# A change to a kernel

A Trainium2 kernel in raw Bass. Each change is traced through the code before it is run; then its result is given, and at the end why.

## The inputs

From the reference program:

~~~python
D_MODEL = 1024
BATCH = 1
SEQ = 256
DEPTH = 2
PLE_DIM = 256
ROPE_THETA = 500000.0
NORM_EPS = 1e-6
Q_BLOCK = 128
DA_HEADS = 4
DA_DQK = 64
DA_DV = 2 * DA_DQK
DA_ROT = DA_DQK // 4
SSD_HEADS = 8
SSD_HEADDIM = 64
SSD_DINNER = SSD_HEADS * SSD_HEADDIM
SSD_GROUPS = 2
SSD_DSTATE = 128
SSD_CONV = 4
SSD_CHUNK = 128
SSD_CONV_DIM = SSD_DINNER + 2 * SSD_GROUPS * SSD_DSTATE
GLA_HEADS = 4
GLA_DK = 64
GLA_DV = 128
GLA_GATE_RANK = 16
GLA_GATE_NORMALIZER = 16.0
GLA_CHUNK = 64
DA_WIDTH = DA_HEADS * DA_DV
GLA_WIDTH = GLA_HEADS * GLA_DV
MIX_WIDTH = DA_WIDTH + SSD_DINNER + GLA_WIDTH
D_FF = -(-8 * D_MODEL // (3 * 256)) * 256
IN_SIZES = (
    DA_HEADS * 2 * DA_DQK,
    DA_HEADS * 2 * DA_DQK,
    DA_WIDTH,
    SSD_DINNER,
    SSD_CONV_DIM,
    SSD_HEADS,
    GLA_HEADS * GLA_DK,
    GLA_HEADS * GLA_DK,
    GLA_WIDTH,
    GLA_WIDTH,
    GLA_GATE_RANK,
)
IN_COLS = sum(IN_SIZES)
IN_SPLITS = tuple(int(v) for v in np.cumsum(IN_SIZES)[:-1])
DEPTH_2 = 1
def setup_inputs(seed=0):
    out = dict(first_inputs(seed))
    for name, value in second_inputs(seed + 1).items():
        if name != "x":
            out[name + "_2"] = value
    return out
def setup_inputs(seed=0):
    import zlib
    import numpy as np
    out = dict(_drawn_inputs(seed))
    spreads = {}
    factors = {'da_q_norm': 3.383,
     'da_k_norm': 4.221,
     'da_lambda_q1': 2.843,
     'da_sub_norm': 3.709,
     'ssd_norm': 2.718,
     'gla_b_gate': 5.251,
     'gla_norm': 3.696,
     'norm1_g_2': 3.499,
     'hg_lower_bounds_2': 3.283,
     'hg_norm_g_2': 5.91,
     'conv_b_2': 3.985,
     'lru_b_r_2': 8.0,
     'lru_b_i_2': 7.051,
     'norm2_g_2': 3.295,
     'b_group_2': 4.441,
     'b_router_2': 5.323,
     'final_g_2': 2.818}
    for name, (base, spread) in spreads.items():
        noise = np.random.default_rng([zlib.crc32(name.encode()), seed]).standard_normal(out[name].shape)
        drawn = base * np.exp(spread * noise) if base else spread * noise
        out[name] = __import__('jax').numpy.asarray(drawn.astype(out[name].dtype))
    for name, factor in factors.items():
        out[name] = (out[name] * factor).astype(out[name].dtype)
    return out
~~~

## The kernel

This version passes the check below. Parts that the changes do not touch are left out, as marked.

~~~python
import math
from contextlib import ExitStack
import concourse.bass as bass
from concourse import mybir
import numpy as np
F32 = mybir.dt.float32
I32 = mybir.dt.int32
U32 = mybir.dt.uint32
ACT = mybir.ActivationFunctionType
ALU = mybir.AluOpType
AX = mybir.AxisListType
P = 128
D = 1024
KD = D // P
SEQ = 256
NT = SEQ // P
DEPTH = 2
EPS = 1e-6
SLOT = 4096
NB = 3
NPS = 8
# ... lines 22 to 30 left out
NM = 16
NTOK = NM + SEQ
HG_H = 4
LB = 8
NG, EPG = 4, 8
NE = NG * EPG
DE = 512
KE = DE // P
SL = 32
TILE_COLS = NT * SL
SLOTS2 = 2 * TILE_COLS
SLOTS4 = 4 * TILE_COLS
# ... lines 43 to 48 stand in the diff
LOAD_AT = {load: i for i, load in enumerate(LOAD_ORDER)}
LEVELS = [64, 32, 16, 8, 4, 2, 1]
# ... lines 51 to 70 left out
def number_tiles():
    first, n = {}, 0
    for name, count in [("cp", 1)]:
        first[name] = n
# ... lines 75 to 86 left out
        first[name] = n
        n += count
    return first, n
TILE, N_TILES = number_tiles()
# ... lines 91 to 133 left out
def rows(out, w, k_chunks, last_tile=None):
# ... lines 135 to 162 left out
def program(nc, d, out):
# ... lines 164 to 174 left out
    for c, (parts, _) in enumerate(LOADS):
        filled[c % NB] += 16 * len(parts)
        full_at.append(filled[c % NB])
    with ExitStack() as ctx:
# ... lines 179 to 181 left out
        def sem(name):
            if name not in sems:
                sems[name] = ctx.enter_context(nc.semaphore(name))
            return sems[name]
        ring = sb("weights", [P, NB, SLOT])
# ... lines 187 to 190 left out
        xn = sb("xn", [P, NT, D])
# ... lines 192 to 200 left out
        ident = sb("ident", [P, P])
# ... lines 202 to 218 left out
        st1 = sb("st1", [P, 64])
        st2 = sb("st2", [P, 64])
# ... lines 221 to 227 left out
        psum = [ctx.enter_context(nc.psum_tensor(f"bank{i}", [P, 512], F32)) for i in range(NPS)]
# ... lines 229 to 267 left out
        mflat = mix[:, :, :].rearrange("p a b -> p (a b)")
# ... lines 269 to 299 left out
        G = c.take(HG_H, SEQ)
        ke0 = c.take(HG_H, P)
        acc = c.take(NT, HG_H, P)
        S = c.take(2, HG_H, P)
# ... lines 304 to 308 left out
        ra = c.take(KD, NTOK)
        iu = c.take(KD, NTOK)
        th = c.take(KD, NTOK)
# ... lines 312 to 317 left out
        ket = heads(spare[:, 3072:3584])
        kem = heads(spare[:, 3584:4096])
        gel = spare[:, 0:2048].rearrange("p (a b) -> p a b", a=KD)
# ... lines 321 to 333 left out
        yE = c.take(D)
        pickw = c.take(2, NT, SL)
        pickT = c.take(P)
        pick = c.take(NT, 4 * SL)
        assert c.at <= 22400 - SLOT
        hidE = bc[:, NBC2:NBC2 + DE]
# ... lines 340 to 345 stand in the diff
        logits = bc[:, NBC2 + DE + 128:NBC2 + DE + 200].rearrange("p (t e) -> p t e", t=NT)
        place = s8[:, 28:30, :].rearrange("p a b -> p (a b)")[:, 0:SL]
        order = s8[:, 27, :]
        masked = s8[:, 6:8, :]
        first, second = s8[:, 8:10, :], s8[:, 10:12, :]
        group = s8[:, 12:14, 0:NG]
        penalty = s8[:, 12:14, NG:2 * NG]
        best_at = s8[:, 12:14, 2 * NG:2 * NG + 8].bitcast(U32)
        small = s8[:, 14:16, :]
        moe_bank = [psum[(i + N_TILES - 2) % NPS] for i in range(NPS)]
        ring_slots = [ring[:, (N_LOADS - NB + q) % NB, :] for q in range(NB)]
        expert_slot = [extra_slot[:, :], early_slot, ring_slots[0], *[arena_slots[:, i, :] for i in range(4)], ring_slots[1], ring_slots[2], turned_rows[:, 0:SLOT]]
# ... lines 358 to 361 left out
        def bc2v(name):
            o, n = BC2[name]
            return bc[:, o:o + n]
# ... lines 365 to 369 left out
            def next(self, name, by=1):
                self.seen[name] = self.seen.get(name, 0) + by
                return self.seen[name]
        def psum_full(tile):
            return sem(f"psum_full{tile % NPS}")
        def psum_free(tile):
            return sem(f"psum_free{tile % NPS}")
# ... lines 377 to 422 left out
        def _(sp):
# ... lines 424 to 426 left out
            wsrc = [wg, wg, wu, wu, wd, wd]
            def expert_load(at, c6, pair):
                if isinstance(pair, int):
                    v = wsrc[c6][2 * pair + c6 % 2]
                else:
                    v = wsrc[c6][bass.ds(pair * 2 + c6 % 2, 1)].rearrange("e p n -> (e p) n")
                sp.dma_start(expert_slot[at], v).then_inc(sem(f"expert_chunk{at}"), 16)
# ... lines 434 to 439 stand in the diff
            sp.dma_start(h[:, 1, :], d["x"][0, P:SEQ, :]).then_inc(sem("x_loaded1"), 16)
            sp.dma_start(slot(0, 4, 512, 2048), q_weights[:, 4:8, :]).then_inc(chunk_full(0), 16)
            for ch, (parts, _) in enumerate(LOADS):
# ... lines 443 to 452 left out
                for off, k, nn, src, *part in parts:
                    dst = slot(ch, k, nn, off)
                    if part:
                        dst = dst[:, :, part[0][0]:part[0][1]]
                    sp.dma_start(dst, src).then_inc(sem(f"chunk_full{ch % NB}"), 16)
            def chunk_used(n, c6):
                if c6 < 2:
                    sp.wait_ge(sem("gate_full"), n + 1)
                elif c6 < 4:
                    sp.wait_ge(sem("up_full"), n + 1)
                else:
                    sp.wait_ge(sem("y_full"), n * 2 + 2)
            def ring_free(q):
# ... lines 466 to 468 left out
                else:
                    sp.wait_ge(psum_full(at), fills(at))
            sp.wait_ge(psum_full(TILE["u7", 4] + 3), fills(TILE["u7", 4] + 3))
# ... lines 472 to 474 left out
            sp.wait_ge(sem("merged_ready"), 4)
            for i in range(3, 7):
                load(i)
            for i in range(7, 9):
                ring_free(i - 6)
# ... lines 480 to 494 stand in the diff
                sp.wait_ge(sem("y_full"), 2 * PAIRS)
                with sp.Fori(1, n_passes) as turn:
                    with sp.Fori(0, PAIRS) as i:
                        n = turn * PAIRS + i
                        for c6 in range(6):
                            if c6 % 2 == 0:
                                chunk_used(n - 1, c6)
                            expert_load(c6, c6, i)
# ... lines 503 to 509 stand in the diff
        def _(g):
            n = Counts()
            g.memset(ident[:, :], 0.0).then_inc(sem("g_zero"), 1)
# ... lines 513 to 537 left out
                g.tensor_tensor(st2[:, at:at + cols], st1[:, at:at + cols], mhalf[:, 0:cols], ALU.pow).then_inc(sem("power_done"), 1)
# ... lines 539 to 568 left out
        def _(pe):
# ... lines 570 to 656 left out
            for layer in range(DEPTH):
# ... lines 658 to 942 left out
                def down(j, name, first, last):
                    pairs = 2 if j < DOWN_CHUNKS - 1 else KF // 2 - 2 * j
                    return seven(T("dn"), name, hid_blocks(2 * j, pairs), lambda s_: hsum[:, j % 2, s_], down_blocks(ch + j, pairs),
                                 lambda s_: wsum[:, (FFN_CHUNKS + j) % 2, s_, 0:512 * pairs].rearrange("p (a n) -> p a n", a=pairs), first, last)
# ... lines 947 to 1162 left out
                    tile = TILE["wo2"] + 2 * t + half
# ... lines 1164 to 1250 left out
            def gather_two(two, part, first_bank, before):
                pe.wait_ge(sem("pick_ready"), two + 2)
                if before:
                    for half in range(2):
                        pe.wait_ge(sem(f"y_ready{half}"), before)
                for q in range(2):
                    for c2 in range(2):
                        o = P * (4 * part + 2 * q + c2)
                        for t in range(NT):
                            ins = mm(places(moe_bank[first_bank + q], SLOTS4 * c2, 4, t), xn[:, t, o:o + P], pick[:, t, :], start=True, stop=True)
                    ins.then_inc(sem("xs_full"), 1)
# ... lines 1262 to 1282 stand in the diff
                        pe.wait_ge(sem("xs_ready"), all_ready)
# ... lines 1284 to 1310 stand in the diff
                    ins = nc.tensor.transpose(moe_bank[0][:, P * m:P * m + P], hidE[:, P * m:P * m + P], ident[:, :])
                ins.then_inc(sem("hidT_full"), 1)
# ... lines 1313 to 1322 stand in the diff
                return [landed(n, 4 + e).rearrange("p (k n) -> p k n", k=KE) for e in range(2)]
            def rows_down(n):
                w = down_weights(n)
                for half in range(2):
                    for k in range(KE):
                        ins = down(n, w, half, k)
                    ins.then_inc(sem("y_full"), 1)
            def up(n):
                if n:
                    pe.wait_ge(sem("hidT_ready"), n)
                if n > 1:
                    pe.wait_ge(sem("pickT_ready"), n - 1)
                if n in (0, PAIRS - 1):
# ... lines 1336 to 1344 stand in the diff
                    gather_two(n // 2 + 1 if n % 2 == 0 else (n + 1) // 2, n % 2, 2, n + 1)
                elif n == PAIRS - 4:
                    gather(FIRST_GATHERS, n + 1)
            up(0)
            pe.wait_ge(sem("passes_ready"), 1)
            n_passes = pe.value_load(passes[0:1, 0:1], min_val=1, max_val=MAX_PASSES)
# ... lines 1351 to 1374 stand in the diff
                gather(n + 1 + FIRST_GATHERS - PAIRS, n)
                pe.wait_ge(sem("hidT_ready"), n)
                pe.wait_ge(sem("pickT_ready"), n)
                expand(n, 0, 0, n * 2 + 1, n * 2 + 2).then_inc(sem("gate_full"), 1)
                expand(n, 2, 1, n * 2 + 1, n * 2 + 2).then_inc(sem("up_full"), 1)
                hidden_turned(n)
                sum_up(n - 1, False)
                picks_turned(n)
                pe.wait_ge(sem("hidT_ready"), n + 1)
# ... lines 1384 to 1388 left out
            pe.wait_ge(sem("pickT_ready"), n_passes * PAIRS)
            for half in range(2):
# ... lines 1391 to 1398 stand in the diff
            n = Counts()
            def copy(dst, tile, src, func=ACT.Copy, **kw):
                act.wait_ge(psum_full(tile), fills(tile))
                act.activation(dst, src, func, **kw).then_inc(psum_free(tile), 1)
# ... lines 1403 to 1442 left out
                    act.dma_start(bc2v("fin"), d["final_g_2"].partition_broadcast(P)).then_inc(sem("late_rows_loaded"), 16)
                elif c == 3:
                    act.dma_start(bc2v("brt"), d["b_router_2"][0].rearrange("g e -> (g e)").partition_broadcast(P)).then_inc(sem("late_rows_loaded"), 16)
            for layer in range(DEPTH):
# ... lines 1447 to 1552 left out
                for t, half in ((0, 0), (0, 1), (1, 1), (1, 0)):
                    act.wait_ge(sem("gate_in"), n.next("gate_in"))
                    dst = sg[:, t, 512 * half:512 * half + 512]
                    act.activation(dst, dst, ACT.Sigmoid).then_inc(sem("gate_sig"), 1)
                if layer == DEPTH - 1:
                    act.wait_ge(sem("act_input_ready"), n.next("act_input_ready"))
# ... lines 1559 to 1568 left out
            def level_exp(i):
# ... lines 1570 to 1572 left out
                act.activation(wlev[i % 2], wlev[i % 2], ACT.Exp, scale=-1.0).then_inc(sem("w_ready"), 1)
            def copy_lx(i):
                for j in range(2):
                    tile = TILE["lx", i] + j
                    copy(lx[:, 2 * i + j, CONV - 1:], tile, psum[tile % NPS][:, 0:NTOK])
            def copy_unit(u):
                dst, func = ((ly, ACT.Copy), (ga, ACT.Sigmoid), (gb, ACT.Sigmoid))[u // 4]
                copy_pair(dst[:, 2 * (u % 4):2 * (u % 4) + 2, :], TILE["unit", u], func)
            act.wait_ge(sem("f_ready"), n.next("f_ready"))
# ... lines 1582 to 1590 stand in the diff
                copy_lx(i)
# ... lines 1592 to 1594 left out
            act.activation(wlev[1], G, ACT.Exp).then_inc(sem("qexp_done"), 1)
# ... lines 1596 to 1608 left out
            for name, dst, o in (("lr_r", ra, CP2["br"]), ("lr_i", iu, CP2["bi"])):
# ... lines 1610 to 1623 stand in the diff
                act.wait_ge(psum_full(tile), fills(tile))
                act.activation(unit_p1[c], psum[tile % NPS][:, 0:256], ACT.Copy).then_inc(sem("unit_p1_copied"), 1)
            def unit_sigmoid(c):
                dst = (ga[:, 4:8, :], gb[:, 0:4, :], gb[:, 4:8, :])[c]
                act.wait_ge(sem("unit_ready"), n.next("unit_ready"))
                act.activation(dst, dst, ACT.Sigmoid).then_inc(sem("unit_gates"), 1)
# ... lines 1630 to 1634 left out
            for t in range(NT):
                for half in range(2):
# ... lines 1637 to 1644 stand in the diff
                    act.wait_ge(sem("hid_ready"), n)
# ... lines 1646 to 1663 stand in the diff
            TT, TS, STT = nc.vector.tensor_tensor, nc.vector.tensor_scalar, nc.vector.scalar_tensor_tensor
            def bank(tile):
                return psum[tile % NPS]
            def rsqrt(cols, width):
                TS(st1[:, 0:cols], st1[:, 0:cols], 1.0 / width, EPS, ALU.mult, ALU.add).then_inc(sem("power_asked"), 1)
                v.wait_ge(sem("power_done"), n.next("power_done"))
            def sum_squares(t):
                nc.vector.tensor_tensor_reduce(out=xn[:, t, :], in0=h[:, t, :], in1=h[:, t, :], scale=1.0, scalar=0.0,
                                               op0=ALU.mult, op1=ALU.add, accum_out=st1[:, t:t + 1]).then_inc(sem("dve_step"), 1)
# ... lines 1673 to 1675 left out
                v.wait_ge(sem("power_done"), n.next("power_done"))
# ... lines 1677 to 1685 left out
            def add_part(tile, t, half):
                k = tile + 2 * t + half
                dst = h[:, t, 512 * half:512 * half + 512]
                v.wait_ge(psum_full(k), fills(k))
                TT(dst, dst, bank(k)[:, :], ALU.add).then_inc(psum_free(k), 1)
                v.wait_ge(psum_free(k), fills(k))
            def step():
                v.wait_ge(sem("dve_step"), n.next("dve_step"))
            class Seven:
# ... lines 1695 to 1698 left out
                def landed(self, name):
                    k = self.tile(name)
                    v.wait_ge(psum_full(k), fills(k))
                    return bank(k)[:, :]
# ... lines 1703 to 1746 left out
            def squares(t, half, begin):
# ... lines 1748 to 1791 left out
            for layer in range(DEPTH):
# ... lines 1793 to 1836 left out
                    v.wait_ge(sem("power_done"), n.next("power_done"))
# ... lines 1838 to 1873 left out
                def scores_in(t):
                    o = P * t
                    for hp in range(2):
                        for comp in range(2):
# ... lines 1878 to 1881 left out
                            dst = sc[t][:, 2 * i:2 * i + 2, :]
# ... lines 1883 to 2240 left out
                            v.wait_ge(sem("power_done"), n.next("power_done"))
                            TS(hmeta[0:NM, :], hmeta[0:NM, :], st2[0:NM, 2:3], None, ALU.mult).then_inc(sem("meta_ready"), 1)
                            TT(s8[:, 16, 0:4], cp2[:, 8:12], cp2[:, 12:16], ALU.subtract).then_inc(sem("act_input_ready"), 1)
                            v.wait_ge(sem("act_input_ready"), n.next("act_input_ready"))
# ... lines 2245 to 2351 left out
            for hh in range(HG_H):
                nc.vector.tensor_tensor_scan(Gm[:, hh, :], ones[:, 0:NM], fT[:, hh, 0:NM], 0.0, ALU.mult, ALU.add).then_inc(sem("dve_step"), 1)
# ... lines 2354 to 2366 stand in the diff
            v.wait_ge(sem("dve_step"), n.next("dve_step"))
            TT(ket, ket, kT[:, :, NM:NM + P], ALU.mult).then_inc(sem("ke_ready"), 1)
# ... lines 2369 to 2489 left out
            TT(gel, gel, ly, ALU.mult).then_inc(sem("act_input_ready"), 1)
            v.wait_ge(sem("act_input_ready"), n.next("act_input_ready"))
            v.wait_ge(sem("lam_ln"), n.next("lam_ln"))
            lam8 = s8[:, 21, 0:8]
            TS(lam8, cp2[:, 72:80], -1.0, 0.0, ALU.mult, ALU.max).then_inc(sem("dve_step"), 1)
            v.wait_ge(sem("dve_step"), n.next("dve_step"))
            TT(lam8, lam8, s8[:, 20, 0:8], ALU.add).then_inc(sem("dve_step"), 1)
            v.wait_ge(sem("dve_step"), n.next("dve_step"))
            TS(lam8, lam8, -8.0, None, ALU.mult).then_inc(sem("dve_step"), 1)
            v.wait_ge(sem("dve_step"), n.next("dve_step"))
# ... lines 2500 to 2519 stand in the diff
            for m in range(KD):
                nc.vector.tensor_tensor_scan(th[:, m, :], ra[:, m, :], xc[:, m, :], 0.0, ALU.mult, ALU.add).then_inc(sem("dve_step"), 1)
                v.wait_ge(sem("dve_step"), n.next("dve_step"))
            unit_results(0, ga[:, 4:8, :], unit_done)
            STT(th[:, :, NM:], th[:, :, NM:], 0.5, ly, ALU.mult, ALU.mult).then_inc(sem("lru_ready"), 1)
# ... lines 2525 to 2550 left out
            def rows_merged(t):
# ... lines 2552 to 2558 left out
                if t:
                    parts = ((0, 0), (1, 0), (0, 1), (1, 1))
                else:
                    parts = ((0, 0), (0, 1), (1, 0), (1, 1))
                for part, half in parts:
                    ins = merged_part(part, half)
# ... lines 2565 to 2576 stand in the diff
                v.wait_ge(psum_full(k), fills(k))
                STT(logits[:, t, :], bank(k)[:, 0:NG + NE], st2[:, t:t + 1], bc[:, BC2["bg"][0]:BC2["bg"][0] + NG + NE],
                    ALU.mult, ALU.add).then_inc(psum_free(k), 1)
                v.wait_ge(psum_free(k), fills(k))
                gl, sm = logits[:, t, 0:NG], small[:, t, :]
                nc.vector.reduce_max(sm[:, 0:1], gl, axis=AX.X).then_inc(sem("dve_step"), 1)
                v.wait_ge(sem("dve_step"), n.next("dve_step"))
                STT(group[:, t, :], gl, sm[:, 0:1], order[:, 0:NG], ALU.is_equal, ALU.mult).then_inc(sem("dve_step"), 1)
# ... lines 2585 to 2621 left out
            v.sem_inc(psum_free(RANK_TILE[1]), 1)
            v.sem_inc(sem("rank_shifted"), 1)
            v.sem_inc(sem("pick_ready"), 1)
            cnt, np_ = s8[:, 19, 0:1], s8[:, 20, 0:1]
            def gates():
# ... lines 2627 to 2634 stand in the diff
                STT(total, small[:, :, 8 + NG], 1.0, total, ALU.add, ALU.mult).then_inc(sem("dve_step"), 1)
# ... lines 2636 to 2638 left out
                TT(w2, w1, small[:, :, 8 + NG], ALU.mult).then_inc(sem("dve_step"), 1)
                v.wait_ge(sem("dve_step"), n.next("dve_step"))
                for t in range(NT):
                    TS(gate[:, t, :], first[:, t, :], small[:, t, 17:18], None, ALU.mult).then_inc(sem("dve_step"), 1)
# ... lines 2643 to 2662 left out
            def pick_weights(i, n, before):
                if before is not None:
                    v.wait_ge(sem("pickT_full"), before)
                for t in range(NT):
                    for e in range(2):
                        r_ = rank[:, t, bass.ds(i * 2 + e, 1)]
                        g_ = gate[:, t, bass.ds(i * 2 + e, 1)]
                        ins = TS(pickw[:, e, t, :], place, r_, g_, ALU.is_equal, ALU.mult)
                ins.then_inc(sem("pickw_ready"), 1)
            def rows_in(n):
                for q in range(2):
                    v.wait_ge(sem("xs_full"), n * 2 + q + 1)
                    TT(xsE[1][:, 4 * q:4 * q + 4, 0:SLOTS2], moe_bank[2 + q][:, 0:4 * SLOTS2].rearrange("p (k n) -> p k n", k=4),
                       g2c[:, 4 * q:4 * q + 4].unsqueeze(2).to_broadcast([P, 4, SLOTS2]), ALU.mult).then_inc(sem("xs_ready"), 1)
            def rows_in_two(two, part, first_bank):
                for q in range(2):
                    v.wait_ge(sem("xs_full"), 4 * two + 2 * part + q + 3)
                    k = 4 * part + 2 * q
                    TT(xsE[two % 2][:, k:k + 2, 0:SLOTS4], moe_bank[first_bank + q][:, 0:2 * SLOTS4].rearrange("p (k n) -> p k n", k=2),
                       g2c[:, k:k + 2].unsqueeze(2).to_broadcast([P, 2, SLOTS4]), ALU.mult).then_inc(sem("xs_ready"), 1)
            def hidden(n):
                v.wait_ge(sem("sil_ready"), n + 1)
# ... lines 2685 to 2698 stand in the diff
            pick_rows(1, 4, 2)
            gates()
            pick_weights(0, 0, None)
            v.wait_ge(sem("count_full"), 1)
            nc.vector.reduce_max(cnt, bank(RANK_TILE[0])[:, 0:2 * NE], axis=AX.X).then_inc(sem("dve_step"), 1)
# ... lines 2704 to 2706 left out
            hidden(0)
            rows_in_two(0, 0, 2)
# ... lines 2709 to 2715 stand in the diff
                picks_back(i)
# ... lines 2717 to 2719 left out
                    rows_in(PAIRS - 1)
# ... lines 2721 to 2728 stand in the diff
                    with v.Fori(0, PAIRS) as i:
                        n_ = turn * PAIRS + i
                        v.wait_ge(sem("rank_shifted"), turn + 1)
                        pick_rows(i, 2, n_ * 2)
                        pick_weights(i, n_, n_)
                        rows_in(n_)
                        hidden(n_)
# ... lines 2736 to 2757 stand in the diff
        'w_ffn_down', 'ple_w_proj', 'ple_w_gate', 'meta_tokens_2', 'norm1_g_2', 'w_in_2', 'hg_lower_bounds_2',
# ... lines 2759 to 2776 left out
~~~

## The check

Each version is built for the chip and then run in the instruction-level simulator with its race detector on. The run must end, and the outputs must be finite and agree with the reference within bounds. A version can fail by a data race, a semaphore race, a deadlock, NaN or inf, wrong values, a read of memory that it has not written, or a refusal by the build. The simulator fills memory that was never written with NaN and refuses most reads of bytes that still belong to an earlier tile.

## Change 1, to the kernel above

~~~diff
--- before.py
+++ after.py
@@ -43,6 +43,8 @@
 PAIRS = NE // 2
 NXS = 10
 MAX_PASSES = P // SL
+FIRST_PARTS = 4
+RESIDUAL_AT = 10
 FIRST_GATHERS = 2 + PAIRS // 2 - 1
 LOAD_ORDER = ([(0, c6) for c6 in range(4)] + [load for n in range(1, PAIRS) for load in [(n, c6) for c6 in range(4)] + [(n - 1, 4), (n - 1, 5)]]
               + [(PAIRS - 1, 4), (PAIRS - 1, 5)])
@@ -340,6 +342,8 @@
         silE = mflat[:, 512:1024]
         hidT = mflat[:, 0:512].rearrange("p (k n) -> p k n", k=KE)
         xsE = [v.rearrange("p (k n) -> p k n", k=KD) for v in (mflat[:, 1024:3072], rows_late[:, :])]
+        last_hidT = mflat[:, 1024:1536].rearrange("p (k n) -> p k n", k=KE)
+        late_pickT = mflat[:, 1536:1536 + P]
         gate = bc[:, NBC2 + DE:NBC2 + DE + 64].rearrange("p (t n) -> p t n", t=NT)
         rank = bc[:, NBC2 + DE + 64:NBC2 + DE + 128].rearrange("p (t n) -> p t n", t=NT)
         chosen = s8[:, 22:24, :]
@@ -434,6 +438,16 @@
             def load(i):
                 n, c6 = LOAD_ORDER[i]
                 expert_load(i % NXS, c6, n)
+            def first_refill(part):
+                if part < FIRST_PARTS - 1:
+                    sp.wait_ge(sem("first_gate_parts"), part + 1)
+                else:
+                    sp.wait_ge(sem("gate_full"), 1)
+                width = SLOT // FIRST_PARTS
+                for i in (NXS, NXS + 1):
+                    n, c6 = LOAD_ORDER[i]
+                    sp.dma_start(expert_slot[i % NXS][:, width * part:width * part + width],
+                                 wsrc[c6][2 * n + c6 % 2][:, width * part:width * part + width]).then_inc(sem(f"expert_chunk{i % NXS}"), 16)
             q_weights = LOADS[0][0][0][3]
             sp.dma_start(h[:, 0, :], d["x"][0, 0:P, :]).then_inc(sem("x_loaded0"), 16)
             sp.dma_start(slot(0, 4, 512), q_weights[:, 0:4, :]).then_inc(sem("first_part_full"), 16)
@@ -480,15 +494,24 @@
                 load(i)
             sp.wait_ge(psum_full(ROUTE_TILE[1]), fills(ROUTE_TILE[1]))
             load(9)
-            for i in range(NXS, 6 * PAIRS - 2):
+            for part in range(FIRST_PARTS):
+                first_refill(part)
+            for i in range(NXS + 2, 6 * PAIRS - 8):
                 chunk_used(*LOAD_ORDER[i - NXS])
                 load(i)
-            for e in range(2):
-                chunk_used(*LOAD_ORDER[6 * PAIRS - 2 + e - NXS])
-            for k in range(KE):
+            def in_parts(n, c6, parts, landed):
                 for e in range(2):
-                    i = 6 * PAIRS - 2 + e
-                    sp.dma_start(expert_slot[i % NXS][:, D * k:D * k + D], wsrc[4 + e][NE - 2 + e][:, D * k:D * k + D]).then_inc(sem(f"last_down{k}"), 16)
+                    chunk_used(*LOAD_ORDER[LOAD_AT[n, c6 + e] - NXS])
+                width = SLOT // parts
+                for part in range(parts):
+                    for e in range(2):
+                        at = LOAD_AT[n, c6 + e] % NXS
+                        sp.dma_start(expert_slot[at][:, width * part:width * part + width],
+                                     wsrc[c6 + e][2 * n + e][:, width * part:width * part + width]).then_inc(sem(landed(part, at)), 16)
+            in_parts(PAIRS - 1, 0, 2, lambda part, at: f"expert_chunk{at}" if part else "late_gate")
+            in_parts(PAIRS - 1, 2, 2, lambda part, at: f"expert_chunk{at}" if part else "late_up")
+            in_parts(PAIRS - 2, 4, KE, lambda part, at: f"late_down{part}")
+            in_parts(PAIRS - 1, 4, KE, lambda part, at: f"last_down{part}")
             sp.wait_ge(sem("passes_ready"), 1)
             n_passes = sp.value_load(passes[0:1, 0:1], min_val=1, max_val=MAX_PASSES)
             with sp.If(n_passes > 1):
@@ -503,7 +526,7 @@
             for t in range(NT):
                 for half in range(2):
                     o = 512 * half
-                    sp.wait_ge(sem("rows_scaled"), 2 * t + half + 1)
+                    sp.wait_ge(sem(f"rows_scaled{t}"), half + 1)
                     sp.dma_start(out[0, P * t:P * t + P, o:o + 512], xn[:, t, o:o + 512]).then_inc(sem("out_stored"), 16)
             sp.wait_ge(sem("out_stored"), 16 * 2 * NT)
         @block.gpsimd
@@ -1262,21 +1285,33 @@
             def landed(n, c6):
                 if isinstance(n, int):
                     at, times = LOAD_AT[n, c6] % NXS, LOAD_AT[n, c6] // NXS + 1
-                    if n < PAIRS - 1 or c6 < 4:
+                    if at < 2 and times > 1:
+                        times += FIRST_PARTS - 1
+                    if n < PAIRS - 2 or c6 < 4:
                         pe.wait_ge(sem(f"expert_chunk{at}"), 16 * times)
                 else:
                     at = c6
-                    before = len(range(c6, 6 * PAIRS - 2, NXS))
+                    before = len(range(c6, 6 * PAIRS - 4, NXS))
+                    if at < 2:
+                        before += FIRST_PARTS - 1
                     pe.wait_ge(sem(f"expert_chunk{at}"), n * 16 + 16 * (1 + before - PAIRS))
                 return expert_slot[at]
             def rows_of_pair(n):
                 if not isinstance(n, int) or n == 0 or n == PAIRS - 1:
                     return xsE[1], 0
                 return xsE[(n - 1) // 2 % 2], SLOTS2 * ((n - 1) % 2)
-            def expand(n, chunk, bank, half_ready, all_ready):
-                w = [landed(n, chunk + e).rearrange("p (k n) -> p k n", k=KD) for e in range(2)]
+            def expand(n, chunk, bank, half_ready, all_ready, parts=None):
+                late = isinstance(n, int) and n == PAIRS - 1
+                if late:
+                    pe.wait_ge(sem("late_up" if chunk else "late_gate"), 32)
+                    w = [expert_slot[LOAD_AT[n, chunk + e] % NXS].rearrange("p (k n) -> p k n", k=KD) for e in range(2)]
+                else:
+                    w = [landed(n, chunk + e).rearrange("p (k n) -> p k n", k=KD) for e in range(2)]
                 xs, o = rows_of_pair(n)
                 for k in range(KD):
+                    if late and k == KD // 2:
+                        for e in range(2):
+                            landed(n, chunk + e)
                     if k == 0 and chunk == 0:
                         pe.wait_ge(sem("xs_ready"), half_ready)
                     if k == KD // 2 and chunk == 0:
@@ -1284,27 +1319,33 @@
                     for e in range(2):
                         ins = mm(moe_bank[bank][TILE_COLS * e:TILE_COLS * e + TILE_COLS, :], xs[:, k, o + TILE_COLS * e:o + TILE_COLS * e + TILE_COLS],
                                  w[e][:, k, :], start=(k == 0), stop=(k == KD - 1), skip_group_check=True)
+                    if parts and k < KD - 1 and (k + 1) % (KD // FIRST_PARTS) == 0:
+                        ins.then_inc(sem(parts), 1)
                 return ins
-            def sum_part(e, t, half, first):
+            def sum_part(e, t, half, first, weights=pickT):
                 r = TILE_COLS * e + SL * t
-                return mm(moe_bank[4 + 2 * t + half][:, :], pickT[r:r + SL, :], yE[r:r + SL, 512 * half:512 * half + 512],
+                return mm(moe_bank[4 + 2 * t + half][:, :], weights[r:r + SL, :], yE[r:r + SL, 512 * half:512 * half + 512],
                           start=first, stop=True, skip_group_check=True)
-            def sum_first(first):
+            def sum_first(first, weights=pickT):
                 for e in range(2):
                     for t in range(NT):
-                        ins = sum_part(e, t, e, first)
+                        ins = sum_part(e, t, e, first, weights)
                 return ins.then_inc(sem("sum_first_done"), 1)
-            def sum_second(half, t):
-                return sum_part(1 - half, t, half, False)
-            def sum_up(n, first):
+            def sum_second(half, t, weights=pickT):
+                return sum_part(1 - half, t, half, False, weights)
+            def residual(i):
+                t, half = i // 2, i % 2
+                mm(moe_bank[4 + i][:, :], ident[:, :], xn[:, t, :].rearrange("p (k j) -> p j k", k=KD)[:, 64 * half:64 * half + 64, :],
+                   start=False, stop=True, skip_group_check=True)
+            def sum_up(n, first, weights=pickT):
                 for half in range(2):
                     pe.wait_ge(sem(f"y_ready{half}"), n + 1)
                 pe.wait_ge(sem("pickT_ready"), n + 1)
-                sum_first(first)
+                sum_first(first, weights)
                 pe.wait_ge(sem("sum_first_done"), n + 1)
                 for half in range(2):
                     for t in range(NT):
-                        sum_second(half, t)
+                        sum_second(half, t, weights)
             def hidden_turned(n):
                 pe.wait_ge(sem("hid_ready"), n + 1)
                 for m in range(KE):
@@ -1313,10 +1354,10 @@
             def picks_turned(n):
                 pe.wait_ge(sem("pickw_ready"), n + 1)
                 nc.tensor.transpose(moe_bank[1][:, 0:P], pickw.rearrange("p e t j -> p (e t j)"), ident[:, :]).then_inc(sem("pickT_full"), 1)
-            def down(n, w, half, k):
+            def down(n, w, half, k, rows=hidT):
                 for e in range(2):
                     at = TILE_COLS * e
-                    ins = mm(moe_bank[2 + half][at:at + TILE_COLS, :], hidT[:, k, at:at + TILE_COLS], w[e][:, k, 512 * half:512 * half + 512],
+                    ins = mm(moe_bank[2 + half][at:at + TILE_COLS, :], rows[:, k, at:at + TILE_COLS], w[e][:, k, 512 * half:512 * half + 512],
                              start=(k == 0), stop=(k == KE - 1), skip_group_check=True)
                 return ins
             def down_weights(n):
@@ -1336,9 +1377,11 @@
                     half_ready, all_ready = n * 2 + 1, n * 2 + 2
                 else:
                     half_ready, all_ready = [4 + 4 * ((n - 1) // 2) + 2 * part for part in range(2)]
-                expand(n, 0, 0, half_ready, all_ready).then_inc(sem("gate_full"), 1)
+                expand(n, 0, 0, half_ready, all_ready, "first_gate_parts" if n == 0 else None).then_inc(sem("gate_full"), 1)
                 if n == 0:
                     chosen_counts()
+                if n == PAIRS - 1:
+                    sum_up(n - 2, False)
                 expand(n, 2, 1, half_ready, all_ready).then_inc(sem("up_full"), 1)
             def next_rows(n):
                 if n < PAIRS - 4:
@@ -1351,24 +1394,38 @@
             gather_two(0, 0, 2, 0)
             gather_two(0, 1, 6, 0)
             hidden_turned(0)
-            for n_ in range(PAIRS - 1):
+            for n_ in range(PAIRS - 2):
                 up(n_ + 1)
                 if n_:
                     sum_up(n_ - 1, n_ == 1)
+                if n_ >= RESIDUAL_AT:
+                    residual(n_ - RESIDUAL_AT)
                 pe.wait_ge(sem("hidT_ready"), n_ + 1)
                 pe.wait_ge(sem("xs_ready"), min(6 + 2 * n_, 2 * PAIRS) if n_ else 4)
                 rows_down(n_)
                 hidden_turned(n_ + 1)
                 picks_turned(n_)
                 next_rows(n_)
-            sum_up(PAIRS - 2, False)
+            up(PAIRS - 1)
+            w_late, w_last = down_weights(PAIRS - 2), down_weights(PAIRS - 1)
+            pe.wait_ge(sem("hidT_ready"), PAIRS - 1)
+            pe.wait_ge(sem("xs_ready"), 2 * PAIRS)
+            for k in range(KE):
+                pe.wait_ge(sem(f"late_down{k}"), 32)
+                for half in range(2):
+                    ins = down(PAIRS - 2, w_late, half, k)
+                    if k == KE - 1:
+                        ins.then_inc(sem("y_full"), 1)
+                if k == 1:
+                    hidden_turned(PAIRS - 1)
+                    picks_turned(PAIRS - 2)
             picks_turned(PAIRS - 1)
+            sum_up(PAIRS - 2, False, late_pickT)
             pe.wait_ge(sem("hidT_ready"), PAIRS)
-            w_last = down_weights(PAIRS - 1)
             for k in range(KE):
                 pe.wait_ge(sem(f"last_down{k}"), 32)
                 for half in range(2):
-                    ins = down(PAIRS - 1, w_last, half, k)
+                    ins = down(PAIRS - 1, w_last, half, k, last_hidT)
                     if k == KE - 1:
                         ins.then_inc(sem("y_full"), 1)
             def pair(n):
@@ -1391,8 +1448,8 @@
                 pe.wait_ge(sem(f"y_ready{half}"), n_passes * PAIRS)
             sum_first(False)
             pe.wait_ge(sem("sum_first_done"), n_passes * PAIRS)
-            for half in range(2):
-                for t in range(NT):
+            for t in range(NT):
+                for half in range(2):
                     sum_second(half, t).then_inc(sem("sum_done"), 1)
         @block.scalar
         def _(act):
@@ -1582,9 +1639,9 @@
             act.activation(fT, fT, ACT.Ln).then_inc(sem("f_ln"), 1)
             copy_pair(qT[:, 0:2, :], TILE["hq"])
             level_exp(0)
-            act.wait_ge(sem("gend_ready"), n.next("gend_ready"))
+            act.wait_ge(sem("act_input_ready"), n.next("act_input_ready"))
             act.activation(fT[:, :, 0:NM], fT[:, :, 0:NM], ACT.Exp)
-            act.activation(ket, ket, ACT.Exp).then_inc(sem("gend_exp"), 1)
+            act.activation(ket, ket, ACT.Exp).then_inc(sem("act_result_ready"), 1)
             copy_pair(qT[:, 2:4, :], TILE["hq"] + 1)
             level_exp(1)
             for i in range(4):
@@ -1610,14 +1667,14 @@
                 for m in range(LB):
                     copy(dst[:, m, :], TILE[name] + m, psum[(TILE[name] + m) % NPS][:, 0:NTOK], ACT.Sigmoid, bias=cp2[:, o + m:o + m + 1])
             act.wait_ge(sem("act_input_ready"), n.next("act_input_ready"))
-            act.activation(gel, gel, ACT.Tanh, scale=math.sqrt(2 / math.pi)).then_inc(sem("gelu_tanh"), 1)
-            act.wait_ge(sem("loga_ready"), n.next("loga_ready"))
+            act.activation(gel, gel, ACT.Tanh, scale=math.sqrt(2 / math.pi)).then_inc(sem("act_result_ready"), 1)
+            act.wait_ge(sem("act_input_ready"), n.next("act_input_ready"))
             act.activation(th, ra, ACT.Tanh, scale=-1.0).then_inc(sem("act_step"), 1)
             act.wait_ge(sem("act_step"), n.next("act_step"))
-            act.activation(ra, ra, ACT.Exp).then_inc(sem("a_ready"), 1)
+            act.activation(ra, ra, ACT.Exp).then_inc(sem("act_result_ready"), 1)
             copy_unit(4)
-            act.wait_ge(sem("sq_ready"), n.next("sq_ready"))
-            act.activation(th, th, ACT.Sqrt).then_inc(sem("sq_done"), 1)
+            act.wait_ge(sem("act_input_ready"), n.next("act_input_ready"))
+            act.activation(th, th, ACT.Sqrt).then_inc(sem("act_result_ready"), 1)
             copy_unit(5)
             def unit_p1_copy(c):
                 tile = TILE["u7", c]
@@ -1637,8 +1694,8 @@
                     tile = TURN_TILE[t] + half
                     copy(xT[:, 4 * half:4 * half + 4, NM + P * t:NM + P * t + P], tile,
                          psum[tile % NPS][:, :].rearrange("p (j t) -> p j t", j=4))
-            act.wait_ge(sem("route_exp_asked"), 1)
-            act.activation(small[:, :, 8:8 + NG + 1], small[:, :, 8:8 + NG + 1], ACT.Exp).then_inc(sem("route_exp"), 1)
+            act.wait_ge(sem("act_input_ready"), n.next("act_input_ready"))
+            act.activation(small[:, :, 8:8 + NG + 1], small[:, :, 8:8 + NG + 1], ACT.Exp).then_inc(sem("act_result_ready"), 1)
             def pair(n, turn0):
                 act.wait_ge(sem("gate_full"), n + 1)
                 if not turn0 or n:
@@ -1646,18 +1703,22 @@
                 act.activation(silE, moe_bank[0][:, :], ACT.Silu).then_inc(sem("sil_ready"), 1)
             for i in range(PAIRS):
                 pair(i, True)
+            for i in (PAIRS - 2, PAIRS - 1):
+                act.wait_ge(sem("y_full"), 2 * i + 2)
+                act.activation(yE[:, 512:1024], moe_bank[3][:, :], ACT.Copy).then_inc(sem("y_ready1"), 1)
             act.wait_ge(sem("passes_ready"), 1)
             n_passes = act.value_load(passes[0:1, 0:1], min_val=1, max_val=MAX_PASSES)
             with act.If(n_passes > 1):
                 with act.Fori(1, n_passes) as turn:
                     with act.Fori(0, PAIRS) as i:
                         pair(turn * PAIRS + i, False)
+            for i in range(2 * NT):
+                act.wait_ge(sem("sum_done"), i + 1)
+                act.activation(silE, moe_bank[4 + i][:, :], ACT.Square, accum_out=st1[:, 40 + i:41 + i]).then_inc(sem("squares_done"), 1)
+            act.wait_ge(sem("first_scale_ready"), 1)
             for half in range(2):
-                for t in range(NT):
-                    act.wait_ge(sem("rows_summed"), n.next("rows_summed"))
-                    o = 512 * half
-                    act.activation(xn[:, t, o:o + 512], h[:, t, o:o + 512], ACT.Square,
-                                   accum_out=st1[:, 40 + 2 * t + half:41 + 2 * t + half]).then_inc(sem("squares_done"), 1)
+                row = xn[:, 0, 512 * half:512 * half + 512]
+                act.activation(row, row, ACT.Copy, scale=st2[:, 0:1]).then_inc(sem("rows_scaled0"), 1)
         @block.vector
         def _(v):
             n = Counts()
@@ -2354,13 +2415,13 @@
                 v.wait_ge(sem("dve_step"), n.next("dve_step"))
             TT(fT[:, :, 0:NM], Gm[:, :, NM - 1:NM].to_broadcast([P, 4, NM]), Gm, ALU.subtract).then_inc(sem("dve_step"), 1)
             v.wait_ge(sem("dve_step"), n.next("dve_step"))
-            TT(ket, G[:, :, P - 1:P].to_broadcast([P, 4, P]), G[:, :, 0:P], ALU.subtract).then_inc(sem("gend_ready"), 1)
-            v.wait_ge(sem("gend_ready"), n.next("gend_ready"))
+            TT(ket, G[:, :, P - 1:P].to_broadcast([P, 4, P]), G[:, :, 0:P], ALU.subtract).then_inc(sem("act_input_ready"), 1)
+            v.wait_ge(sem("act_input_ready"), n.next("act_input_ready"))
             level_diff(1)
             for i in range(2):
                 v.wait_ge(psum_free(TILE["hq"] + i), fills(TILE["hq"] + i))
             level_in(0)
-            v.wait_ge(sem("gend_exp"), n.next("gend_exp"))
+            v.wait_ge(sem("act_result_ready"), n.next("act_result_ready"))
             v.wait_ge(sem("zeros"), n.next("zeros"))
             TT(ke4[:, :, :, 0:NM], fT[:, :, 0:NM].unsqueeze(2).to_broadcast([P, HG_H, 4, NM]),
                kT[:, :, 0:NM].unsqueeze(2).to_broadcast([P, HG_H, 4, NM]), ALU.mult).then_inc(sem("dve_step"), 1)
@@ -2500,20 +2561,20 @@
             for m in range(LB):
                 for name in ("lr_r", "lr_i"):
                     v.wait_ge(psum_free(TILE[name] + m), fills(TILE[name] + m))
-            TT(ra, ra, lam8.unsqueeze(2).to_broadcast([P, 8, NTOK]), ALU.mult).then_inc(sem("loga_ready"), 1)
-            v.wait_ge(sem("loga_ready"), n.next("loga_ready"))
+            TT(ra, ra, lam8.unsqueeze(2).to_broadcast([P, 8, NTOK]), ALU.mult).then_inc(sem("act_input_ready"), 1)
+            v.wait_ge(sem("act_input_ready"), n.next("act_input_ready"))
             TT(xc, xc, iu, ALU.mult).then_inc(sem("dve_step"), 1)
             v.wait_ge(sem("dve_step"), n.next("dve_step"))
-            v.wait_ge(sem("gelu_tanh"), n.next("gelu_tanh"))
+            v.wait_ge(sem("act_result_ready"), n.next("act_result_ready"))
             STT(ly, gel, 1.0, ly, ALU.add, ALU.mult).then_inc(sem("dve_step"), 1)
             v.wait_ge(sem("dve_step"), n.next("dve_step"))
-            v.wait_ge(sem("a_ready"), n.next("a_ready"))
+            v.wait_ge(sem("act_result_ready"), n.next("act_result_ready"))
             TT(iu, ra, ra, ALU.mult).then_inc(sem("dve_step"), 1)
             v.wait_ge(sem("dve_step"), n.next("dve_step"))
-            STT(th, iu, 1.0, th, ALU.add, ALU.mult).then_inc(sem("sq_ready"), 1)
-            v.wait_ge(sem("sq_ready"), n.next("sq_ready"))
+            STT(th, iu, 1.0, th, ALU.add, ALU.mult).then_inc(sem("act_input_ready"), 1)
+            v.wait_ge(sem("act_input_ready"), n.next("act_input_ready"))
             unit_w_sums(0)
-            v.wait_ge(sem("sq_done"), n.next("sq_done"))
+            v.wait_ge(sem("act_result_ready"), n.next("act_result_ready"))
             TT(xc, xc, th, ALU.mult).then_inc(sem("dve_step"), 1)
             v.wait_ge(sem("dve_step"), n.next("dve_step"))
             unit_w_sums(1)
@@ -2565,12 +2626,12 @@
                     if half:
                         ins.then_inc(sem("m2_ready"), 1)
                 v.wait_ge(sem("m2_ready"), n.next("m2_ready", 2))
-                add_part(TILE["wo2"], t, 0)
+                for half in range(2):
+                    v.sem_inc(psum_free(TILE["wo2"] + 2 * t + half), 1)
                 nc.vector.tensor_tensor_reduce(out=mflat[:, 1024 * t:1024 * t + 1024], in0=xn[:, t, :], in1=xn[:, t, :], scale=1.0, scalar=0.0,
                                                op0=ALU.mult, op1=ALU.add, accum_out=st1[:, t:t + 1]).then_inc(sem("dve_step"), 1)
                 step()
                 TS(st1[:, t:t + 1], st1[:, t:t + 1], 1.0 / D, EPS, ALU.mult, ALU.add).then_inc(sem("power_asked"), 1)
-                add_part(TILE["wo2"], t, 1)
             def choice(t):
                 k = ROUTE_TILE[t]
                 v.wait_ge(sem("power_done"), n.next("power_done"))
@@ -2627,8 +2688,9 @@
                 for t in range(NT):
                     TS(small[:, t, 8:8 + NG], logits[:, t, 0:NG], small[:, t, 0:1], None, ALU.subtract)
                 ins = TT(small[:, :, 8 + NG], small[:, :, 21], small[:, :, 20], ALU.subtract)
-                ins.then_inc(sem("route_exp_asked"), 1)
-                v.wait_ge(sem("route_exp"), 1)
+                ins.then_inc(sem("act_input_ready"), 1)
+                v.wait_ge(sem("act_input_ready"), n.next("act_input_ready"))
+                v.wait_ge(sem("act_result_ready"), n.next("act_result_ready"))
                 total, w1, w2 = small[:, :, 16], small[:, :, 17], small[:, :, 18]
                 nc.vector.reduce_sum(total, small[:, :, 8:8 + NG], axis=AX.X).then_inc(sem("dve_step"), 1)
                 v.wait_ge(sem("dve_step"), n.next("dve_step"))
@@ -2685,14 +2747,14 @@
                 v.wait_ge(sem("up_full"), n + 1)
                 TT(hidE.rearrange("p (m j) -> p j m", m=KE), silE.rearrange("p (j m) -> p j m", m=KE),
                    moe_bank[1][:, :].rearrange("p (j m) -> p j m", m=KE), ALU.mult).then_inc(sem("hid_ready"), 1)
-            def hidden_back(n):
+            def hidden_back(n, dst=hidT):
                 v.wait_ge(sem("hidT_full"), n + 1)
-                nc.vector.tensor_copy(hidT, moe_bank[0][:, :].rearrange("p (k n) -> p k n", k=KE)).then_inc(sem("hidT_ready"), 1)
-            def picks_back(n):
+                nc.vector.tensor_copy(dst, moe_bank[0][:, :].rearrange("p (k n) -> p k n", k=KE)).then_inc(sem("hidT_ready"), 1)
+            def picks_back(n, dst=pickT):
                 v.wait_ge(sem("pickT_full"), n + 1)
-                nc.vector.tensor_copy(pickT, moe_bank[1][:, 0:P]).then_inc(sem("pickT_ready"), 1)
-            def rows_back(n):
-                for half in range(2):
+                nc.vector.tensor_copy(dst, moe_bank[1][:, 0:P]).then_inc(sem("pickT_ready"), 1)
+            def rows_back(n, halves=range(2)):
+                for half in halves:
                     v.wait_ge(sem("y_full"), n * 2 + half + 1)
                     nc.vector.tensor_copy(yE[:, 512 * half:512 * half + 512], moe_bank[2 + half][:, :]).then_inc(sem(f"y_ready{half}"), 1)
             rows_in(0)
@@ -2709,7 +2771,7 @@
             rows_in_two(0, 1, 6)
             hidden_back(0)
             pick_rows(3, 4, 6)
-            for i in range(PAIRS - 1):
+            for i in range(PAIRS - 2):
                 hidden(i + 1)
                 rows_back(i)
                 hidden_back(i + 1)
@@ -2721,8 +2783,13 @@
                 pick_weights(i + 1, i + 1, i + 1)
                 if i % 2 and i + 4 < PAIRS:
                     pick_rows(i + 4, 4 if i + 5 < PAIRS else 2, 2 * i + 8)
+            hidden(PAIRS - 1)
+            hidden_back(PAIRS - 1, last_hidT)
+            picks_back(PAIRS - 2, late_pickT)
+            pick_weights(PAIRS - 1, PAIRS - 1, PAIRS - 1)
+            rows_back(PAIRS - 2, (0,))
             picks_back(PAIRS - 1)
-            rows_back(PAIRS - 1)
+            rows_back(PAIRS - 1, (0,))
             with v.If(n_passes > 1):
                 with v.Fori(1, n_passes) as turn:
                     TS(rank, rank, float(SL), None, ALU.subtract).then_inc(sem("rank_shifted"), 1)
@@ -2736,22 +2803,27 @@
                         hidden_back(n_)
                         picks_back(n_)
                         rows_back(n_)
-            for half in range(2):
-                for t in range(NT):
-                    v.wait_ge(sem("sum_done"), NT * half + t + 1)
-                    dst = h[:, t, 512 * half:512 * half + 512]
-                    TT(dst, dst, moe_bank[4 + 2 * t + half][:, :], ALU.add).then_inc(sem("rows_summed"), 1)
-            for t in range(NT):
-                v.wait_ge(sem("squares_done"), NT + t + 1)
+            def gained(t):
+                for half in range(2):
+                    o = 512 * half
+                    v.wait_ge(sem("sum_done"), 2 * t + half + 1)
+                    TT(xn[:, t, o:o + 512], moe_bank[4 + 2 * t + half][:, :], bc2v("fin")[:, o:o + 512], ALU.mult).then_inc(sem("rows_gained"), 1)
+            def mean_square(t):
+                v.wait_ge(sem("squares_done"), 2 * t + 2)
                 TT(st1[:, t:t + 1], st1[:, 40 + 2 * t:41 + 2 * t], st1[:, 41 + 2 * t:42 + 2 * t], ALU.add).then_inc(sem("dve_step"), 1)
                 step()
                 TS(st1[:, t:t + 1], st1[:, t:t + 1], 1.0 / D, EPS, ALU.mult, ALU.add).then_inc(sem("power_asked"), 1)
-            for t in range(NT):
-                v.wait_ge(sem("power_done"), n.next("power_done"))
-                for half in range(2):
-                    o = 512 * half
-                    STT(xn[:, t, o:o + 512], h[:, t, o:o + 512], st2[:, t:t + 1], bc2v("fin")[:, o:o + 512],
-                        ALU.mult, ALU.mult).then_inc(sem("rows_scaled"), 1)
+            gained(0)
+            mean_square(0)
+            gained(1)
+            mean_square(1)
+            v.wait_ge(sem("rows_gained"), 2 * NT)
+            v.wait_ge(sem("power_done"), n.next("power_done"))
+            v.sem_inc(sem("first_scale_ready"), 1)
+            v.wait_ge(sem("power_done"), n.next("power_done"))
+            for half in range(2):
+                row = xn[:, 1, 512 * half:512 * half + 512]
+                TS(row, row, st2[:, 1:2], None, ALU.mult).then_inc(sem("rows_scaled1"), 1)
 _INS = ['x', 'p', 'positions', 'attn_norm', 'w_in', 'da_q_norm', 'da_k_norm', 'da_lambda_q1', 'da_lambda_k1',
         'da_lambda_q2', 'da_lambda_k2', 'da_sub_norm', 'ssd_conv_w', 'ssd_conv_b', 'ssd_dt_bias', 'ssd_a_log',
         'ssd_d', 'ssd_norm', 'gla_w_gate2', 'gla_b_gate', 'gla_norm', 'w_out', 'ffn_norm', 'w_ffn_gate', 'w_ffn_up',
~~~

### Trace

1. Hunks in order.
- Constants `FIRST_PARTS = 4`, `RESIDUAL_AT = 10`.
- `last_hidT` (mflat 1024:1536) and `late_pickT` (mflat 1536:1664), inside `xsE[0]`.
- SP: loads 10 and 11 in four parts; pairs 14 and 15 in parts, with semaphores `late_gate`, `late_up`, `late_down{k}`, `last_down{k}`.
- Output stores wait `rows_scaled{t}`.
- PE: `landed`, `expand`, the sums, `residual` into banks 4..7, a new tail for pairs 14 and 15, and `sum_done` in t-then-half order.
- ACT: merged semaphores `act_input_ready`/`act_result_ready`, copies of bank 3 to yE, squares from PSUM, row 0 scaling.
- DVE: merged semaphores, `add_part` replaced by `sem_inc`, a new tail, `gained`/`mean_square`.

2. Load indices. `LOAD_ORDER` has 96 entries: (n,0) for n≥1 sits at 4+6(n-1). So (2,0),(2,1) are 10,11 in slots 0,1; (15,0..3) are 88..91 in slots 8,9,0,1; (14,4..5) are 92,93 in slots 2,3; (15,4..5) are 94,95 in slots 4,5. The whole-load loop covers 12..87. Nothing is skipped or loaded twice.

3. Can the refill of slots 0,1 overwrite weights in use? `expand(0,0,...)` increments `first_gate_parts` at k=1,3,5, giving 3. Part p covers columns 1024p..1024p+1023, which is k=2p,2p+1 of width 512. Parts 0,1,2 wait for 1,2,3 and part 3 waits for `gate_full` 1. Both experts' matmuls of that k precede the increment, and the Trainium skill states that matmuls complete in program order. Closed.

4. Counts on `expert_chunk0`: load 0 gives 16 and load 10 gives 64, total 80. `landed(2,0)` has times 2+3=5, so 80. Load 80: 9+3=12, and the increments are 1+4+7=12. Load 90 part 1 makes 13; `landed(15,2)` waits 90//10+1+3=13. Slot 8: load 88 part 1 is the ninth increment, and times is 9. `late_gate` gets 16 from each of two experts, 32. The waits are always for the full total, so no partial DMA count can satisfy them.

5. Later passes: `before = len(range(c6, 92, 10))` is 10 for c6 0,1 (plus 3 = 13), and 9 for 2..5. Slots 2,3 lose loads 92,93, slots 4,5 lose 94,95. At n=16 the wait is 16·(before+1), which is the first dynamic load. These agree.

6. SP waits for reuse: 88,89 need (13,2..3), `up_full` 14; 90,91 need (12,4..5), `y_full` 26; 92,93 need (14,0..1), `gate_full` 15; 94,95 need (14,2..3), `up_full` 15. All precede the PE's own need of those loads, so no cycle appears here.

7. Tail handshake. PE loop n_ = 0..13; residual runs at n_=10..13 with i=0..3. The sums of n_=13 cover pair 12; `up(15)` covers pair 13 between gate and up. It needs `y_ready` 14 and `pickT_ready` 14, which DVE gives in i=13 before `hidden(15)`. PE then runs k=0,1 of down(14), waits `hid_ready` 16 and `pickw_ready` 15; DVE's `pick_weights(14)` precedes `hidden(15)`, which needs only `up_full` 16 and `sil_ready` 16. DVE next needs `hidT_full` 16 and `pickT_full` 15, both issued at k==1. Then `pick_weights(15)` gives `pickw_ready` 16, and `rows_back(14,(0,))` waits `y_full` 29. `picks_turned(15)` depends on neither y. No deadlock.

8. Does `last_hidT` clobber live rows? `rows_of_pair(13)` and (14) give index 6%2=0, so `xsE[0]` is read until expand(14). The write waits `hidT_full` 16, and `late_pickT` waits `pickT_full` 15; both follow expand(14) on PE. Pair 15 and later passes read `xsE[1]`. Also hidT stays intact for down(14), and pickT is last read by sum 13 before `picks_back(15)`. Closed.

9. Banks in the tail. Bank 0 and bank 1 transposes follow `hid_ready` 16, after both readers. `picks_turned(15)` rewrites bank 1 after `pickw_ready` 16; `picks_back(14)` stands before those TS on DVE, a strict FIFO. `pick_weights` already counts on its last TS for four writes. Banks 2,3 are rewritten by down(15) only after `sum_up(14,...)` has waited both `y_ready` 15.

10. `y_ready1` changes hands. DVE gives 14, ACT gives 15 and 16. ACT's first waits `y_full` 30, after PE waited `y_ready1` 14. ACT's overwrite of yE waits the `y_full` that stands after the last sum reading it. Later DVE increments follow PE's wait for 16. Ordered.

11. Merged semaphores. DVE increments `act_input_ready` in the order s8, ket, gel, loga, th, route; ACT waits in the same order, 1..6 on the visible lines, and DVE waits after each. `act_result_ready`: ket, gelu, ra, th, route on both sides. A later increment cannot stand for an earlier one, since each queue is in order.

12. Residual value. xn feeds the gather in chunks against weights whose partition p holds rows 8p..8p+7, so xn column 128k+j is model column 8j+k. `"p (k j) -> p j k"` with j 64·half.. gives model columns 512·half... in natural order. Start is False on banks started by `sum_up(0, True)`, so it adds. The sum of squares is taken over xn and the logits multiply by st2 afterwards, so xn holds the unnormalised rows there; whether a hidden line rescales xn later is not printed. `sum_second` into bank 4+i comes from a 32-row tile while the residual takes all rows, including that row group, and it follows on the same queue.

13. Removed `add_part`: it held the `psum_full` wait and the update of h. The `sem_inc` on `psum_free` comes after `m2_ready`, the last merged part, so the fill count keeps one increment per fill. Final readers of h are gone. The wait inside `merged_part` is among lines left out.

14. Final rows. `sum_done` i+1 now matches bank 4+i. ACT squares that bank and DVE multiplies it by fin, both upon the same count: nothing orders the two reads. The Trainium skill says ScalarE and VectorE reads of one bank and quadrant at once raise an error on the chip. Do the bytes race? Both only read, and no PE write follows, so no value depends on order. The check names accesses in conflict; whether its detector counts read with read cannot be read from the code. This stays open.

15. Scaling: `first_scale_ready` comes after `rows_gained` 4 and the first `power_done`; ACT scales row 0 in place, DVE row 1 after the second. Stores wait `rows_scaled0`/`1` per half. `silE` as square output is last read by `hidden`, long before. The scale operand is a [P,1] SBUF column, legal.

16. Forecast: counts, slots and hand-offs all close. The riskiest new access is the shared read of banks 4..7 by ACT and DVE, harmless to the data but a bank conflict on silicon; next is the reuse of `xsE[0]`, closed by `v.wait_ge(sem("hidT_full"), n + 1)`. A pass is the likelier result, with a bank conflict report as the main alternative.

Verdict before the run: it passes the check (chance of passing: 66 in 100).

### Result

The version failed with a data race.

~~~text
PsumBankConflict: PSUM bank conflict (core 0): Activation READ(bank7) and the earlier DVE READ(bank7) both use PSUM bank 7, partitions 0-31, and nothing orders them: the earlier instruction is DVE instruction #1537 and engine Activation is only synchronized with DVE instructions through #1536.
Prior Instruction I-10309 : DVE TensorTensor wait:S[sum_done]>=1 out=[dt.float32@xn_set:[[2048, 128], [1, 512]]] in=[dt.float32@bank7_set:[[512, 128], [1, 512]], dt.float32@bc_set+512:[[2352, 128], [1, 512]]] op=AluOpType.mult  update:S[rows_gained]++1
Current Instruction I-6905 : ACT Activation wait:S[sum_done]>=1 out=[dt.float32@mix_set+512:[[3072, 128], [1, 512]], dt.float32@st1_set+40:[[64, 128], [1, 1]]] in=[dt.float32@bank7_set:[[512, 128], [1, 512]], 0, 1, 0] func=ActivationFunctionType.Square  update:S[squares_done]++1
~~~

## Trying a fix

Step 14 found this and left it open: Activation I-6905 (`Square`, i = 0) and DVE I-10309 (`gained(0)`) both wait only `sum_done` >= 1 and read bank 7, `moe_bank[4]`. Each bank needs one reader to wait for the other; `rows_gained` already counts the DVE reads in bank order.

~~~diff
--- before.py
+++ after.py
@@ -1714,5 +1714,5 @@
                         pair(turn * PAIRS + i, False)
             for i in range(2 * NT):
-                act.wait_ge(sem("sum_done"), i + 1)
+                act.wait_ge(sem("rows_gained"), i + 1)
                 act.activation(silE, moe_bank[4 + i][:, :], ACT.Square, accum_out=st1[:, 40 + i:41 + i]).then_inc(sem("squares_done"), 1)
             act.wait_ge(sem("first_scale_ready"), 1)
~~~

DVE raises `rows_gained` to i + 1 after its read of bank 4+i, itself behind `sum_done` i + 1, so the square follows both PE and DVE on all four banks. No cycle: `gained(0)` gives 2 before `mean_square(0)` waits `squares_done` 2, and `gained(1)` gives 4 before the next. Remaining risks are a later fault hidden so far, such as the repeated ACT writes to `silE`, or wrong values from `residual`. Chance of passing: 77 in 100.

The patched version failed with a data race.

~~~text
RaceCondition: Single-core race (core 0)
WRITE(mix) without proper synchronization with prior op WRITE(mix) which is Activation instruction #343, but this WRITE is only synchronized with Activation instructions through #342.
Prior Instruction I-6905 : ACT Activation wait:S[rows_gained]>=1 out=[dt.float32@mix_set+512:[[3072, 128], [1, 512]], dt.float32@st1_set+40:[[64, 128], [1, 1]]] in=[dt.float32@bank7_set:[[512, 128], [1, 512]], 0, 1, 0] func=ActivationFunctionType.Square  update:S[squares_done]++1
Current Instruction I-6907 : ACT Activation wait:S[rows_gained]>=2 out=[dt.float32@mix_set+512:[[3072, 128], [1, 512]], dt.float32@st1_set+41:[[64, 128], [1, 1]]] in=[dt.float32@bank0_set:[[512, 128], [1, 512]], 0, 1, 0] func=ActivationFunctionType.Square  update:S[squares_done]++1
~~~

### A second try, on top of the first

The first try cured its fault: square 0 (I-6905) now waits `rows_gained` >= 1 and passes; the one it hid shows. I-6907, square 1, writes `mix_set+512`, the bytes I-6905 wrote. The change set this off with `act.activation(silE, moe_bank[4 + i][:, :], ACT.Square, ...)`: all four turns write `silE`, where the removed loop wrote a separate part of `xn` each time. `rows_gained` 2 counts DVE reads, and DVE waits for no square before giving it, so ACT is synchronized only through #342, not #343. Turn 2 is covered by `mean_square(0)`, which waits `squares_done` 2 before `gained(1)`; turns 1 and 3 are not. While all four turns write `silE`, a repair must put each square behind the previous one's completion. ACT's own `squares_done` count does so for every turn, without needing another buffer.

~~~diff
--- before.py
+++ after.py
@@ -1715,4 +1715,6 @@
             for i in range(2 * NT):
                 act.wait_ge(sem("rows_gained"), i + 1)
+                if i:
+                    act.wait_ge(sem("squares_done"), i)
                 act.activation(silE, moe_bank[4 + i][:, :], ACT.Square, accum_out=st1[:, 40 + i:41 + i]).then_inc(sem("squares_done"), 1)
             act.wait_ge(sem("first_scale_ready"), 1)
~~~

After i squares `squares_done` stands at i, so turn i waits for exactly the earlier writes of `silE`; the next increment is ordered after the wait. No cycle arises, since the awaited squares stand earlier on ACT. The accumulator columns differ per turn, and `mean_square` still waits 2 and 4. What remains is a fault in the row scaling or the final stores, or wrong values from `residual`, not yet compared. Chance of passing: 83 in 100.

The patched version passed the check.

The run confirms that the four squares, the scaling and the stores pass together; the patched version was not run on a chip. The patch removes both reported faults. For the second it only meets the check's rule: in the printed lines nothing reads `silE` after the squares, and each accumulator column is separate, so no output depended on the order of those writes. It gives up the overlap of a bank's square with its multiply, and of one square with the next. For turn 2 the `squares_done` wait adds nothing, as that order already stood; separate destinations per turn were the other place to mend.

## Why change 1 failed

Reads of one PSUM bank and quadrant by two different engines need an order between them: the conflict rule counts reads against reads, as the message and the Trainium skill's PSUM page both have it. Before the change the final sums had one reader, DVE, which added them into `h`; ACT squared `h` in SBUF after `rows_summed`.

The second fault falls under another rule of the check: two Activation writes of the same SBUF bytes need a wait or an explicit drain between them, and place in the queue does not replace it. The old loop was clear of it because every square had its own part of `xn`.

A chip would be exposed to the first fault: the same page measured ScalarE reads against VectorE reads on one bank and quadrant as `PSUM_COLLISION` on 20 of 20 executes with the two streams made to overlap, and colliding readers mostly got wrong data. This kernel on a chip: not run.

The trace in hindsight. Step 14 found the exact pair, cited the rule, then asked "Do the bytes race? Both only read" and left the point open. Step 16 called it "harmless to the data" and forecast a pass. The page that step 14 cites reports otherwise: colliding readers mostly get wrong data. The check's list names "a data race" and mentions neither PSUM banks nor, as step 14 has it, "accesses in conflict"; the first result shows that a bank conflict between two reads counts as one.

The second fault was missed, so step 16's "counts, slots and hand-offs all close" went too far. Step 15 compared `silE` as square output with its last reader, `hidden`, but not with the other squares that write it in the same loop. The first fault hid this one, since the run stopped at the first square. The forecast of the first try named the repeated writes to `silE` as a risk, and the first patch left those of turns 1 and 3 unordered.

To carry over. When a change lets two engines access one PSUM bank and quadrant, even at different columns, look for an order between the two accesses; a shared wait on the producer does not order them, and being reads does not excuse them. When a loop writes a throwaway result into one buffer, check each write against the previous turn's write too.
